# A change to a kernel

A Trainium2 kernel in Tile for eight cores. Each change is traced through the code before it is run; then its result is given, and at the end why.

## The inputs

From the reference program:

~~~python
D_MODEL = 1024
BATCH = 1
SEQ = 2048
DEPTH = 1
CHUNK = 64
SB_BLOCK = 128
PLE_DIM = 256
MIX_WIDTH = D_MODEL
SB_WIDTH = MIX_WIDTH // 2
ML_WIDTH = MIX_WIDTH - SB_WIDTH
SB_HEADS = 8
SB_HEAD_DIM = SB_WIDTH // SB_HEADS
ML_HEADS = 4
ML_HEAD_DIM = ML_WIDTH // ML_HEADS
CONV_K = 4
EPS = 1e-6
SPLIT_SIZES = (SB_WIDTH, SB_WIDTH, SB_WIDTH, SB_WIDTH, ML_WIDTH, ML_WIDTH, ML_WIDTH, ML_WIDTH, ML_WIDTH, ML_HEADS, ML_HEADS)
N_IN = 4 * SB_WIDTH + 5 * ML_WIDTH + 2 * ML_HEADS
kernel_name = 'hybrid_stickbreaking_mlstm_block'
_drawn_inputs = setup_float32
def setup_float32(seed: int = 0) -> dict:
    key = jax.random.key(0)
    ks = jax.random.split(key, 15)
    nrm = jax.random.normal
    f32 = jnp.float32
    return {
        'x': nrm(ks[0], (BATCH, SEQ, D_MODEL), f32),
        'p': nrm(ks[1], (DEPTH, BATCH, SEQ, PLE_DIM), f32),
        'pre_norm_w': 1.0 + 0.05 * nrm(ks[2], (DEPTH, D_MODEL), f32),
        'w_in': nrm(ks[3], (DEPTH, D_MODEL, N_IN), f32) * D_MODEL ** -0.5,
        'ml_conv_w': nrm(ks[4], (DEPTH, CONV_K, 2 * ML_WIDTH), f32) * CONV_K ** -0.5,
        'ml_conv_b': 0.02 * nrm(ks[5], (DEPTH, 2 * ML_WIDTH), f32),
        'ml_i_bias': 0.1 * nrm(ks[6], (DEPTH, ML_HEADS), f32),
        'ml_f_bias': jnp.linspace(3.0, 6.0, ML_HEADS, dtype=f32)[None, :] + 0.01 * nrm(ks[7], (DEPTH, ML_HEADS), f32),
        'sb_norm_w': 1.0 + 0.05 * nrm(ks[8], (DEPTH, SB_WIDTH), f32),
        'ml_norm_w': 1.0 + 0.05 * nrm(ks[9], (DEPTH, ML_WIDTH), f32),
        'w_out': nrm(ks[10], (DEPTH, MIX_WIDTH, D_MODEL), f32) * MIX_WIDTH ** -0.5,
        'post_norm_w': 1.0 + 0.05 * nrm(ks[11], (DEPTH, D_MODEL), f32),
        'ple_w_up': nrm(ks[12], (DEPTH, PLE_DIM, D_MODEL), f32) * PLE_DIM ** -0.5,
        'ple_w_gate': nrm(ks[13], (DEPTH, D_MODEL, D_MODEL), f32) * D_MODEL ** -0.5,
        'ple_b_gate': 0.02 * nrm(ks[14], (DEPTH, D_MODEL), f32),
    }
def setup_float32(seed=0):
    import zlib
    import numpy as np
    out = dict(_drawn_inputs(seed))
    spreads = {}
    factors = {'ml_conv_b': 5.754, 'ml_i_bias': 64.0, 'ple_b_gate': 22.889}
    for name, (base, spread) in spreads.items():
        noise = np.random.default_rng([zlib.crc32(name.encode()), seed]).standard_normal(out[name].shape)
        drawn = base * np.exp(spread * noise) if base else spread * noise
        out[name] = __import__('jax').numpy.asarray(drawn.astype(out[name].dtype))
    for name, factor in factors.items():
        out[name] = (out[name] * factor).astype(out[name].dtype)
    return out
def setup_inputs():
    return {k: jnp.asarray(v).astype(jnp.bfloat16) for k, v in setup_float32(0).items()}
~~~

## The kernel

This version passes the check below.

~~~python
import math
from contextlib import ExitStack
import concourse.bass as bass
from concourse import mybir
from concourse.libnrt import PhysicalAddress, get_dma_mask_from_physical, logical_to_physical_core_id
AF = mybir.ActivationFunctionType
ALU = mybir.AluOpType
AX = mybir.AxisListType
F32 = mybir.dt.float32
BF = mybir.dt.bfloat16
FH = mybir.dt.float16
EPS = 1e-6
GROUPS = [list(range(8))]
NOSYNC = mybir.DependencyInfo(mybir.DependencyClass.NoSync, mybir.DependencyReason.DATA)
def input_shard_spec():
    return {}
class ActOrder:
    SETS = {AF.Tanh: 0, AF.Exp: 0, AF.Softplus: 1}
    def __init__(self, tc):
        self.tc, self.nc = tc, tc.nc
        self.prev, self.cur, self.which = [], [], None
    def __call__(self, out, in_, func, **kw):
        inst = self.nc.scalar.activation(out, in_, func, **kw)
        s = self.SETS.get(func)
        if s is None:
            return inst
        if s != self.which:
            self.prev, self.cur, self.which = self.cur, [], s
        for p in self.prev:
            self.tc.add_manual_dep(inst.ins, p.ins.name, NOSYNC, reason="act table order")
        self.cur.append(inst)
        return inst
def kernel(tc, ins, outs):
    nc = tc.nc
    out = outs[0]
    x, w_in = ins["x"][0], ins["w_in"][0]
    act = ActOrder(tc)
    with ExitStack() as st:
        con = st.enter_context(tc.sbuf_pool(name="con", bufs=1))
        big = st.enter_context(tc.sbuf_pool(name="big", bufs=2))
        sb = st.enter_context(tc.sbuf_pool(name="sb", bufs=2))
        pj = st.enter_context(tc.psum_pool(name="pj", bufs=2))
        pz = st.enter_context(tc.psum_pool(name="pz", bufs=3))
        po_ = st.enter_context(tc.psum_pool(name="po", bufs=1))
        pm = st.enter_context(tc.psum_pool(name="pm", bufs=2))
        def bank(name):
            return pm.tile([128, 512], F32, tag="pm", name=name)
        def tbank(name):
            return pm.tile([128, 8, 128], BF, tag="pm", name=name)
        ENG = mybir.EngineType
        sched = tc.manual_schedule(engines={ENG.SP, ENG.Activation, ENG.DVE, ENG.Pool, ENG.PE})
        sched.__enter__()
        xt = {}
        def load_x(key, row):
            t = sb.tile([128, 1024], BF, tag="xt", bufs=5, name="xt")
            d = nc.sync.dma_start(out=t[:], in_=x[row, :])
            xt[key] = t
            return d
        for t in range(4):
            load_x(t, slice(128 * t, 128 * t + 128))
        pid = nc.sync.partition_id()
        par = pid % 2
        head = pid // 2
        prew = con.tile([128, 8], BF, name="prew")
        with nc.allow_non_contiguous_dma(reason="small per-channel vector"):
            nc.scalar.dma_start(out=prew[:], in_=ins["pre_norm_w"][0].rearrange("(k p) -> p k", p=128))
        wqk = con.tile([128, 8, 128], BF, name="wqk")
        wml = con.tile([128, 8, 128], BF, name="wml")
        wt = con.tile([128, 8, 322], BF, name="wt")
        def wsl(dst, off, n):
            nc.sync.dma_start(out=dst, in_=w_in[:, bass.ds(off, n)].rearrange("(k p) c -> p k c", p=128))
        wsl(wt[:, :, 0:64], pid * 64 + 1024, 64)
        wsl(wt[:, :, 64:128], pid * 64 + 3584, 64)
        wsl(wt[:, :, 128:192], pid * 64 + 1536, 64)
        wsl(wt[:, :, 192:256], pid * 64 + 4096, 64)
        wsl(wt[:, :, 258:322], pid * 64 + 3072, 64)
        with nc.allow_non_contiguous_dma(reason="two gate columns"):
            wsl(wt[:, :, 256:257], head + 4608, 1)
            wsl(wt[:, :, 257:258], head + 4612, 1)
        load_x("own", bass.ds(512 + pid * 128, 128))
        wsl(wml[:], par * 512 + head * 128 + 2048, 128)
        wsl(wqk[:, :, 0:64], pid * 64, 64)
        wsl(wqk[:, :, 64:128], pid * 64 + 512, 64)
        convw = con.tile([128, 4], BF, name="convw")
        convb = con.tile([128, 1], BF, name="convb")
        ifb = con.tile([128, 2], BF, name="ifb")
        choff = par * 512 + head * 128
        with nc.allow_non_contiguous_dma(reason="small per-channel vectors"):
            nc.sync.dma_start(out=ifb[:, 0:1], in_=ins["ml_i_bias"][0:1, bass.ds(head, 1)].to_broadcast([128, 1]))
            nc.sync.dma_start(out=ifb[:, 1:2], in_=ins["ml_f_bias"][0:1, bass.ds(head, 1)].to_broadcast([128, 1]))
            nc.sync.dma_start(out=convw[:], in_=ins["ml_conv_w"][0][:, bass.ds(choff, 128)].rearrange("j p -> p j"))
            nc.sync.dma_start(out=convb[:], in_=ins["ml_conv_b"][0:1, bass.ds(choff, 128)].rearrange("o p -> p o"))
        warm = con.tile([128, 1], F32, name="warm")
        nc.vector.memset(warm[:], 0.0)
        act(warm[:], warm[:], AF.Tanh)
        mhalf = con.tile([128, 4], F32, name="mhalf")
        nc.vector.memset(mhalf[:], -0.5)
        idb = con.tile([128, 128], BF, name="idb")
        idf = con.tile([128, 128], F32, name="idf")
        for t in (idb, idf):
            nc.gpsimd.memset(t[:], 0.0)
            nc.gpsimd.affine_select(out=t[:], in_=t[:], pattern=[[-1, 128]], compare_op=ALU.not_equal, fill=1.0, base=0, channel_multiplier=1)
        def rsqrt(ssq, n, w, tag="", bufs=2):
            p = ssq.shape[0]
            ms = sb.tile([p, w], F32, tag=f"ms{w}{tag}", name="ms", bufs=bufs)
            nc.vector.tensor_scalar(ms[:], ssq, 1.0 / n, EPS, op0=ALU.mult, op1=ALU.add)
            r = sb.tile([p, w], F32, tag=f"rs{w}{tag}", name="rs", bufs=bufs)
            nc.gpsimd.tensor_tensor(r[:], ms[:], mhalf[0:p, 0:w], ALU.pow)
            return r
        xL = big.tile([128, 2, 8, 512], BF, tag="big", name="xL")
        xG = big.tile([128, 8, 8, 128], BF, tag="big", name="xG")
        def norm_a(t):
            junk = sb.tile([128, 1024], BF, tag="junk", bufs=1, name="junk")
            ssq = sb.tile([128, 1], F32, tag="ssq", bufs=3, name="ssq")
            act(junk[:], t[:], AF.Square, accum_out=ssq[:])
            return t, rsqrt(ssq[:], 1024, 1, "x", 3)
        def norm_b(tr):
            t, r = tr
            u = sb.tile([128, 1024], BF, tag="r1k", bufs=2, name="u")
            nc.vector.tensor_scalar(u[:], t[:], r[:], None, op0=ALU.mult)
            tp = tbank("tp")
            for k in range(8):
                nc.tensor.transpose(tp[:, k, :], u[:, 128 * k : 128 * k + 128], idb[:])
            return tp
        def norm_c(tp, dst):
            nc.vector.tensor_copy(dst, tp[:])
        def fold(w, n):
            for k in range(8):
                nc.vector.tensor_scalar(w[:, k, :], w[:, k, :], prewf[:, k : k + 1], None, op0=ALU.mult)
        mine = sb.tile([128, 8, 128], BF, tag="t8", bufs=3, name="mine")
        dsts = [xL[:, 0, :, 128 * t : 128 * t + 128] for t in range(4)] + [mine[:]]
        keys = [0, 1, 2, 3, "own"]
        aa, bb_ = {}, {}
        prewf = con.tile([128, 8], F32, name="prewf")
        for step in range(7):
            if step < 5:
                aa[step] = norm_a(xt[keys[step]])
            if 1 <= step < 6:
                bb_[step - 1] = norm_b(aa[step - 1])
            if step >= 2:
                norm_c(bb_[step - 2], dsts[step - 2])
            if step == 1:
                nc.vector.tensor_copy(prewf[:], prew[:])
        fold(wt, 322)
        sched.__exit__(None, None, None)
        fold(wml, 128)
        fold(wqk, 128)
        with tc.collective(replica_groups=GROUPS, shared_outs=[xG[:]], sems=1) as cc:
            inc = cc.remote_dma_broadcast_einops(
                xG[:].rearrange("p r k t -> p r (k t)"), mine[:].rearrange("p k t -> p (k t)"),
                remote_sem=cc.sems[0], repeat="R p f -> S p R f")
            cc.wait_inc(cc.sems[0], inc, acquire=[xG[:]])
        def norm_T(t, dst):
            norm_c(norm_b(norm_a(t)), dst)
        mneg4 = con.tile([128, 4, 128], BF, name="mneg4")
        nc.gpsimd.memset(mneg4[:], 0.0)
        nc.gpsimd.affine_select(out=mneg4[:], in_=mneg4[:], pattern=[[0, 4], [1, 128]], compare_op=ALU.is_ge, fill=-30000.0, base=0, channel_multiplier=-1)
        mstr = con.tile([128, 128], BF, name="mstr")
        nc.gpsimd.memset(mstr[:], 0.0)
        nc.gpsimd.affine_select(out=mstr[:], in_=mstr[:], pattern=[[1, 128]], compare_op=ALU.is_gt, fill=-1e9, base=0, channel_multiplier=-1)
        all8 = con.tile([128, 128], FH, name="all8")
        nc.gpsimd.memset(all8[:], -8.0)
        tri8 = con.tile([128, 128], FH, name="tri8")
        nc.gpsimd.affine_select(out=tri8[:], in_=all8[:], pattern=[[-1, 128]], compare_op=ALU.is_ge, fill=0.0, base=0, channel_multiplier=1)
        sel = con.tile([96, 8], BF, name="sel")
        nc.gpsimd.memset(sel[:], 0.0)
        for g in range(3):
            nc.gpsimd.affine_select(out=sel[:], in_=sel[:], pattern=[[-1, 8]], compare_op=ALU.not_equal, fill=1.0, base=-32 * g, channel_multiplier=1)
        ones8 = con.tile([8, 128], F32, name="ones8")
        nc.vector.memset(ones8[:], 1.0)
        ones1b = con.tile([1, 128], BF, name="ones1b")
        nc.vector.memset(ones1b[:], 1.0)
        LNS = math.log(128 ** -0.5 / 4.0)
        xres = [con.tile([128, 1024], BF, name=f"xres{c}") for c in range(2)]
        ptok = [con.tile([128, 256], BF, name=f"ptok{c}") for c in range(2)]
        nwb = con.tile([128, 8, 128], BF, name="nwb")
        postw = con.tile([128, 1024], BF, name="postw")
        bg = con.tile([1, 1024], BF, name="bg")
        wu = con.tile([128, 2, 1024], BF, name="wu")
        SYNC = mybir.DependencyInfo(mybir.DependencyClass.Sync, mybir.DependencyReason.DATA)
        def late_x(after):
            for t in range(12, 16):
                d = load_x(t, slice(128 * t, 128 * t + 128))
                tc.add_manual_dep(d.ins, after.ins.name, SYNC, reason="late load")
        def late_loads(after):
            ds = []
            for c in range(2):
                ds.append(nc.sync.dma_start(out=xres[c][:], in_=x[bass.ds(c * 1024 + pid * 128, 128), :]))
                ds.append(nc.sync.dma_start(out=ptok[c][:], in_=ins["p"][0, 0][bass.ds(c * 1024 + pid * 128, 128), :]))
            ds.append(nc.sync.dma_start(out=wu[:], in_=ins["ple_w_up"][0].rearrange("(k p) c -> p k c", p=128)))
            for e, nm in enumerate(("sb_norm_w", "ml_norm_w")):
                ds.append(nc.sync.dma_start(out=nwb[:, :, 64 * e : 64 * e + 64], in_=ins[nm][0:1, :].rearrange("o (r p) -> o r p", p=64).to_broadcast([128, 8, 64])))
            ds.append(nc.sync.dma_start(out=postw[:], in_=ins["post_norm_w"][0:1, :].to_broadcast([128, 1024])))
            ds.append(nc.sync.dma_start(out=bg[:], in_=ins["ple_b_gate"][0:1, :]))
            for d in ds:
                tc.add_manual_dep(d.ins, after.ins.name, SYNC, reason="late load")
        qk = con.tile([128, 2048], BF, name="qk")
        dup = con.tile([128, 2048], BF, name="dup")
        mlT = con.tile([128, 2, 2048], BF, name="mlT")
        tok = con.tile([128, 16, 324], BF, name="tok")
        nc.gpsimd.memset(tok[:, :, 322:323], 1.0)
        gif = con.tile([128, 2, 16], F32, name="gif")
        gz = con.tile([128, 16, 128], BF, name="gz")
        go = con.tile([128, 16, 64], BF, name="go")
        cT = con.tile([128, 16], F32, name="cT")
        eg = con.tile([128, 4, 16], F32, name="eg")
        DT = con.tile([128, 16, 128], BF, name="DT")
        msg = [con.tile([128, 8, 65], F32, name=f"msg{c}") for c in range(2)]
        rcv = [con.tile([128, 8, 65], F32, name=f"rcv{c}") for c in range(2)]
        fin = [con.tile([128, 1024], BF, name=f"fin{c}") for c in range(2)]
        C32 = con.tile([128, 65], F32, name="C32")
        nc.gpsimd.memset(C32[:], 0.0)
        m0 = con.tile([1, 1], F32, name="m0")
        nc.gpsimd.memset(m0[:], 0.0)
        rawprev = [None]
        def inproj(p):
            ts_ = slice(512 * p, 512 * p + 512)
            if p in (0, 3):
                rhs = lambda k: xL[:, p // 3, k, :]
                lhs = lambda q, k: xL[:, p // 3, k, 128 * q : 128 * q + 128]
            else:
                rhs = lambda k: xG[:, 4 * (p - 1) : 4 * p, k, :]
                lhs = lambda q, k: xG[:, 4 * (p - 1) + q, k, :]
            def features():
                ps = pj.tile([128, 512], F32, tag="pj", name="ps")
                for k in range(8):
                    nc.tensor.matmul(ps[:], wml[:, k, :], rhs(k), start=(k == 0), stop=(k == 7))
                raw = sb.tile([128, 515], BF, tag="raw", name="raw")
                if p == 0:
                    nc.gpsimd.memset(raw[:, 0:3], 0.0)
                else:
                    nc.gpsimd.tensor_copy(raw[:, 0:3], rawprev[0][:, 512:515])
                rawprev[0] = raw
                nc.scalar.copy(raw[:, 3:515], ps[:])
                acc = sb.tile([128, 512], F32, tag="acc", name="acc")
                nc.vector.tensor_scalar(acc[:], raw[:, 0:512], convw[:, 0:1], convb[:], op0=ALU.mult, op1=ALU.add)
                for j in range(1, 4):
                    nc.vector.scalar_tensor_tensor(acc[:], raw[:, j : j + 512], convw[:, j : j + 1], acc[:], op0=ALU.mult, op1=ALU.add)
                sg = sb.tile([128, 512], BF, tag="sg", name="sg")
                act(sg[:], acc[:], AF.Tanh, scale=0.5)
                mlm = sb.tile([128, 512], BF, tag="mlm", name="mlm", bufs=1)
                nc.vector.scalar_tensor_tensor(mlm[:], sg[:], 1.0, acc[:], op0=ALU.add, op1=ALU.mult)
                gat = sb.tile([128, 8, 512], BF, tag="gat", name="gat")
                with tc.collective(replica_groups=GROUPS, shared_outs=[gat[:]], sems=1) as cc:
                    inc = cc.remote_dma_broadcast_einops(gat[:], mlm[:], remote_sem=cc.sems[0], repeat="R p f -> S p R f")
                    cc.wait_inc(cc.sems[0], inc, acquire=[gat[:]])
                nc.sync.dma_start(out=mlT[:, :, ts_], in_=gat[:, bass.ds(head * 2, 2), :])
                ps = pj.tile([128, 512], F32, tag="pj", name="ps")
                for k in range(8):
                    nc.tensor.matmul(ps[:], wqk[:, k, :], rhs(k), start=(k == 0), stop=(k == 7))
                last = nc.scalar.copy(qk[:, ts_], ps[:])
                nc.sync.dma_start(out=dup[0:64, ts_], in_=qk[64:128, ts_])
                nc.sync.dma_start(out=dup[64:128, ts_], in_=qk[0:64, ts_])
                return last
            def tokens():
                for q in range(4):
                    i = 4 * p + q
                    ps = pj.tile([128, 512], F32, tag="pj", name="ps")
                    for k in range(8):
                        nc.tensor.matmul(ps[:, 0:322], lhs(q, k), wt[:, k, :], start=(k == 0), stop=(k == 7))
                    nc.vector.tensor_copy(tok[:, i, 0:322], ps[:, 0:322])
                    nc.vector.tensor_tensor(gif[:, :, i], ps[:, 256:258], ifb[:], ALU.add)
                g4 = slice(4 * p, 4 * p + 4)
                th = sb.tile([128, 4, 192], BF, tag="th", name="th")
                act(th[:], tok[:, g4, 64:256], AF.Tanh, scale=0.5)
                nc.gpsimd.tensor_scalar(go[:, g4, :], th[:, :, 0:64], 1.0, None, op0=ALU.add)
                nc.vector.scalar_tensor_tensor(gz[:, g4, :], th[:, :, 64:192], 1.0, tok[:, g4, 128:256], op0=ALU.add, op1=ALU.mult)
            if p == 0:
                tokens()
                return features()
            last = features()
            tokens()
            return last
        def gates_pre(h):
            i8 = slice(8 * h, 8 * h + 8)
            tp = bank("tp")
            for g in range(2):
                nc.tensor.transpose(tp[0:8, 128 * g : 128 * g + 128], gif[:, g, i8], idf[:])
            sp = sb.tile([8, 128], F32, tag="sp8", name="sp", bufs=1)
            act(sp[:], tp[0:8, 128:256], AF.Softplus, scale=-1.0)
            ig = sb.tile([8, 128], F32, tag="ig", name="ig", bufs=1)
            nc.vector.tensor_copy(ig[:], tp[0:8, 0:128])
            return sp, ig
        def gates(h, sp, ig):
            i8 = slice(8 * h, 8 * h + 8)
            nB = sb.tile([8, 128], F32, tag="nB", name="nB", bufs=1)
            nc.vector.tensor_tensor_scan(nB[:], ones8[:], sp[:], 0.0, op0=ALU.mult, op1=ALU.add)
            trio = sb.tile([8, 3, 128], F32, tag="trio", name="trio", bufs=1)
            c = trio[:, 0, :]
            nc.vector.tensor_add(c, ig[:], nB[:])
            Mx = sb.tile([8, 128], F32, tag="Mx", name="Mx", bufs=1)
            nc.vector.tensor_tensor_scan(Mx[:], c, c, -1e30, op0=ALU.max, op1=ALU.max)
            rp = bank("rp")
            nc.tensor.transpose(rp[0:1, 0:8], Mx[:, 127:128], idf[0:8, 0:8])
            nc.tensor.transpose(rp[0:1, 8:16], nB[:, 127:128], idf[0:8, 0:8])
            rows = sb.tile([1, 2, 8], F32, tag="rows", name="rows", bufs=1)
            nc.vector.tensor_copy(rows[:].rearrange("p a b -> p (a b)"), rp[0:1, 0:16])
            mrow = sb.tile([1, 9], F32, tag="mrow", name="mrow", bufs=1)
            nc.vector.tensor_copy(mrow[:, 0:1], m0[:])
            nc.vector.tensor_tensor_scan(mrow[:, 1:9], rows[:, 0, :], rows[:, 1, :], m0[:], op0=ALU.max, op1=ALU.subtract)
            mn = sb.tile([1, 16], F32, tag="mn", name="mn", bufs=1)
            nc.vector.tensor_copy(mn[:, 0:8], mrow[:, 0:8])
            nc.vector.tensor_tensor(mn[:, 8:16], mrow[:, 0:8], rows[:, 0, :], ALU.max)
            nc.vector.tensor_copy(m0[:], mrow[:, 8:9])
            bp = bank("bp")
            nc.tensor.matmul(bp[:, 0:16], ones8[0:1, :], mn[:], start=True, stop=True)
            nc.tensor.matmul(bp[0:8, 16:17], mn[:, 0:8], ones8[0:1, 0:1], start=True, stop=True)
            mB = sb.tile([128, 17], F32, tag="mB", name="mB", bufs=1)
            nc.vector.tensor_copy(mB[:, 0:16], bp[:, 0:16])
            nc.vector.tensor_copy(mB[0:8, 16:17], bp[0:8, 16:17])
            N = trio[:, 1, :]
            nc.vector.tensor_scalar(N, Mx[:], mB[0:8, 16:17], None, op0=ALU.max)
            nc.vector.tensor_sub(trio[:, 2, :], nB[:], N)
            parts = []
            for nm, s0, mul, add in (("pN", N, -1.0, 0.0), ("pc", c, 1.0, LNS)):
                f = sb.tile([8, 128], F32, tag="f" + nm, name="f" + nm, bufs=1)
                nc.vector.tensor_scalar(f[:], s0, mul, add, op0=ALU.mult, op1=ALU.add)
                pp = sb.tile([96, 128], BF, tag=nm, name=nm, bufs=1)
                nc.gpsimd.memset(pp[:], 0.0)
                for g in range(3):
                    nc.vector.tensor_copy(pp[32 * g : 32 * g + 8, :], f[:])
                    if g < 2:
                        nc.vector.tensor_sub(f[:], f[:], pp[32 * g : 32 * g + 8, :])
                parts.append(pp)
            cp = bank("cp")
            for g in range(3):
                nc.tensor.transpose(cp[:, 8 * g : 8 * g + 8], trio[:, g, :], idf[0:8, 0:8])
            nc.vector.tensor_scalar(cT[:, i8], cp[:, 0:8], LNS, None, op0=ALU.add)
            ev = sb.tile([128, 4, 8], F32, tag="ev", name="ev", bufs=1)
            nc.vector.tensor_sub(ev[:, 0, :], mB[:, 0:8], cp[:, 8:16])
            nc.vector.tensor_copy(ev[:, 1, :], cp[:, 16:24])
            nc.vector.tensor_sub(ev[:, 2, :], cT[:, i8], mB[:, 8:16])
            nc.vector.tensor_sub(ev[:, 3, :], mB[:, 0:8], mB[:, 8:16])
            act(eg[:, :, i8], ev[:], AF.Exp)
            for g in range(2):
                dp = bank("dp")
                nc.tensor.matmul(dp[:], idb[:], mneg4[:].rearrange("p a b -> p (a b)"), start=True, stop=False)
                for j in range(4):
                    i = 4 * g + j
                    js = slice(128 * j, 128 * j + 128)
                    nc.tensor.matmul(dp[:, js], sel[:, i : i + 1].to_broadcast([96, 128]), parts[0][:], start=False, stop=False)
                    nc.tensor.matmul(dp[:, js], parts[1][:], sel[:, i : i + 1].to_broadcast([96, 128]), start=False, stop=(j == 3))
                act(DT[:, 8 * h + 4 * g : 8 * h + 4 * g + 4, :].rearrange("p a b -> p (a b)"), dp[:], AF.Exp)
        def ml_group(g, m):
            i4 = slice(4 * g, 4 * g + 4)
            q4 = slice((4 * g) % 8, (4 * g) % 8 + 4)
            t0 = 512 * g
            qT = lambda j: mlT[:, 0, t0 + 128 * j : t0 + 128 * j + 128]
            kT = lambda j: mlT[:, 1, t0 + 128 * j : t0 + 128 * j + 128]
            tp = tbank("tp")
            for j in range(4):
                nc.tensor.transpose(tp[:, j, :], kT(j), idb[:])
            kt = sb.tile([128, 4, 128], BF, tag="kt", name="kt", bufs=1)
            nc.scalar.copy(kt[:], tp[:, 0:4, :])
            s = bank("s")
            for j in range(4):
                nc.tensor.matmul(s[:, 128 * j : 128 * j + 128], kT(j), qT(j), start=True, stop=True)
            W = sb.tile([128, 4, 128], BF, tag="W", name="W", bufs=1)
            nc.vector.tensor_mul(W[:].rearrange("p a b -> p (a b)"), s[:], DT[:, i4, :].rearrange("p a b -> p (a b)"))
            vw = sb.tile([128, 4, 65], BF, tag="vw", name="vw", bufs=1)
            nc.gpsimd.tensor_tensor(vw[:], tok[:, i4, 258:323], eg[:, 2, i4].unsqueeze(2).to_broadcast([128, 4, 65]), ALU.mult)
            cp = bank("cp")
            for j in range(4):
                nc.tensor.matmul(cp[:, 65 * j : 65 * j + 65], kt[:, j, :], vw[:, j, :], start=True, stop=True)
            Cb = sb.tile([128, 4, 65], BF, tag="Cb", name="Cb", bufs=1)
            for j in range(4):
                i = 4 * g + j
                nc.gpsimd.tensor_copy(Cb[:, j, :], C32[:])
                nc.vector.scalar_tensor_tensor(C32[:], C32[:], eg[:, 3, i : i + 1], cp[:, 65 * j : 65 * j + 65], op0=ALU.mult, op1=ALU.add)
            ni = bank("ni")
            for j in range(4):
                nc.tensor.matmul(ni[:, 65 * j : 65 * j + 65], qT(j), Cb[:, j, :], start=True, stop=True)
            num = sb.tile([128, 4, 65], F32, tag="num", name="num", bufs=1)
            v4 = lambda b: b[:, 0:260].rearrange("p (a b) -> p a b", a=4)
            nc.vector.tensor_tensor(num[:], v4(ni), eg[:, 0, i4].unsqueeze(2).to_broadcast([128, 4, 65]), ALU.mult)
            n = bank("n")
            for j in range(4):
                nc.tensor.matmul(n[:, 65 * j : 65 * j + 65], W[:, j, :], tok[:, 4 * g + j, 258:323], start=True, stop=True)
            nc.vector.tensor_tensor(num[:], num[:], v4(n), ALU.add)
            den = sb.tile([128, 4], F32, tag="den", name="den", bufs=1)
            nc.vector.scalar_tensor_tensor(den[:], num[:, :, 64], -1.0, eg[:, 1, i4], op0=ALU.mult, op1=ALU.max)
            nc.vector.tensor_tensor(den[:], den[:], num[:, :, 64], ALU.max)
            rd = sb.tile([128, 4], F32, tag="rd", name="rd", bufs=1)
            nc.vector.reciprocal(rd[:], den[:])
            hg = sb.tile([128, 4, 64], F32, tag="hg", name="hg", bufs=1)
            nc.gpsimd.tensor_tensor(hg[:], go[:, i4, :], rd[:].unsqueeze(2).to_broadcast([128, 4, 64]), ALU.mult)
            hh = sb.tile([128, 4, 64], F32, tag="hh", name="hh", bufs=1)
            nc.gpsimd.tensor_tensor(hh[:], num[:, :, 0:64], hg[:], ALU.mult)
            nc.gpsimd.tensor_tensor(hg[:], hh[:], hh[:], ALU.mult)
            nc.vector.tensor_reduce(m[:, q4, 64:65], hg[:], AX.X, ALU.add)
            mb = m[:].rearrange("p r f -> p (r f)").bitcast(BF).rearrange("p (r f) -> p r f", r=8)
            nc.gpsimd.tensor_tensor(mb[:, q4, 64:128], hh[:], gz[:, i4, 64:128], ALU.mult)
        def zpair(s, b, last):
            zs = []
            for bb in (b, b - 1):
                c0 = 128 * max(0, bb - 4 * s)
                z = pz.tile([128, 512], F32, tag="z", name="z")
                if bb >= 4 * s:
                    nc.tensor.matmul(z[:, c0 : c0 + 128], idb[:], mstr[:], start=True, stop=False)
                zs.append((bb, c0, z))
            for e, (bb, c0, z) in enumerate(zs):
                ks = slice(128 * bb, 128 * bb + 128)
                diag = bb >= 4 * s
                for c1, c2 in ((c0 + 128, 512), (c0, c0 + 128)) if diag else ((0, 512),):
                    if c1 == c2:
                        continue
                    qs = slice(512 * s + c1, 512 * s + c2)
                    lh, rh = (dup[0:64, ks], qk[0:64, qs]) if e == 0 else (qk[64:128, ks], dup[64:128, qs])
                    nc.tensor.matmul(z[:, c1:c2], lh, rh, start=not diag, stop=last and c1 in (0, c0))
            return zs
        def sb_keep(s):
            spt = sb.tile([128, 12 + 4 * (s % 2), 512], FH, tag=f"spt{s % 2}", name="spt", bufs=1)
            nc.gpsimd.memset(spt[:, 4 * s + 3, 256:384], 0.0)
            for b in range(4 * s + 3, 0, -2):
                for bb, c0, z in zpair(s, b, True):
                    act(spt[:, bb, c0:512], z[:, c0:512], AF.Softplus, scale=0.125)
            return spt
        def sb_attend(s, spt, m):
            o = po_.tile([128, 4, 64], F32, tag="o", name="o")
            R = None
            for b in range(4 * s + 3, 0, -2):
                for bb, c0, z in zpair(s, b, False):
                    r0 = min(512, c0 + 128) if bb >= 4 * s else 0
                    if bb == 4 * s + 2:
                        R = spt[:, bb + 1, :]
                    elif bb < 4 * s + 2:
                        Rn = sb.tile([128, 512], FH, tag="R", bufs=3, name="R")
                        nc.vector.tensor_tensor(Rn[:, r0:512], spt[:, bb + 1, r0:512], R[:, r0:512], ALU.add)
                        if bb >= 4 * s:
                            nc.gpsimd.memset(Rn[:, r0 - 128 : r0], 0.0)
                        R = Rn[:]
                    if bb < 4 * s + 3:
                        nc.tensor.matmul(z[:, r0:512], all8[:], R[:, r0:512], start=False, stop=False)
                    nc.tensor.matmul(z[:, c0:512], tri8[:], spt[:, bb, c0:512], start=False, stop=True)
                    aT = sb.tile([128, 512], BF, tag="aT", bufs=3, name="aT")
                    act(aT[:, c0:512], z[:, c0:512], AF.Exp, scale=0.125)
                    for j in range(c0 // 128, 4):
                        nc.tensor.matmul(o[:, j, :], aT[:, 128 * j : 128 * j + 128], tok[:, bb, 0:64], start=(bb == 4 * s + 3), stop=(bb == 0 and j == 3))
            i4 = slice(4 * s, 4 * s + 4)
            q4 = slice((4 * s) % 8, (4 * s) % 8 + 4)
            sq = sb.tile([128, 4, 64], F32, tag="on", name="sq", bufs=1)
            act(sq[:], o[:], AF.Square)
            ssq = sb.tile([128, 4], F32, tag="ssq4", name="ssq", bufs=1)
            nc.vector.tensor_reduce(ssq[:].unsqueeze(2), sq[:], AX.X, ALU.add)
            r = rsqrt(ssq[:], 64, 4, "s")
            on = sb.tile([128, 4, 64], F32, tag="on", name="on", bufs=1)
            nc.vector.tensor_tensor(on[:], o[:], r[:].unsqueeze(2).to_broadcast([128, 4, 64]), ALU.mult)
            mb = m[:].rearrange("p r f -> p (r f)").bitcast(BF).rearrange("p (r f) -> p r f", r=8)
            nc.vector.tensor_tensor(mb[:, q4, 0:64], on[:], gz[:, i4, 0:64], ALU.mult)
        def exchange(c):
            with tc.collective(replica_groups=GROUPS, shared_outs=[rcv[c][:]], sems=1) as cc:
                inc = cc.remote_dma_broadcast_einops(rcv[c][:], msg[c][:], remote_sem=cc.sems[0], rearrange="R p S f -> S p R f")
                cc.wait_inc(cc.sems[0], inc, acquire=[rcv[c][:]])
        pT = [con.tile([128, 2, 128], BF, name=f"pT{c}") for c in range(2)]
        def ple_T(c):
            tp = tbank("tp")
            for k in range(2):
                nc.tensor.transpose(tp[:, k, :], ptok[c][:, 128 * k : 128 * k + 128], idb[:])
            nc.vector.tensor_scalar(pT[c][:], tp[:, 0:2, :], 0.5, None, op0=ALU.mult)
        def tail(c, wo, wg):
            y = rcv[c]
            yb = y[:].rearrange("p r f -> p (r f)").bitcast(BF).rearrange("p (r f) -> p r f", r=8)
            sq = sb.tile([128, 4], F32, tag="sq4", name="sq4")
            yq = y[:].rearrange("p (h two) f -> p h two f", two=2)
            nc.vector.tensor_add(sq[:], yq[:, :, 0, 64], yq[:, :, 1, 64])
            r4 = rsqrt(sq[:], 512, 4, "t")
            yn = sb.tile([128, 8, 128], BF, tag="t8", bufs=3, name="yn")
            nc.vector.tensor_mul(yn[:, :, 0:64], yb[:, :, 0:64], nwb[:, :, 0:64])
            for h in range(4):
                hh = slice(2 * h, 2 * h + 2)
                nc.vector.scalar_tensor_tensor(yn[:, hh, 64:128], yb[:, hh, 64:128], r4[:, h : h + 1], nwb[:, hh, 64:128], op0=ALU.mult, op1=ALU.mult)
            yT = sb.tile([128, 8, 128], BF, tag="t8", bufs=3, name="yT")
            tp = tbank("tp")
            for k in range(8):
                nc.tensor.transpose(tp[:, k, :], yn[:, k, :], idb[:])
            nc.scalar.copy(yT[:, 0:4], tp[:, 0:4])
            nc.vector.tensor_copy(yT[:, 4:8], tp[:, 4:8])
            po = [pj.tile([128, 512], F32, tag="pj", name="po") for _ in range(2)]
            ssq = sb.tile([128, 2], F32, tag="ssqo", name="ssqo")
            for h in range(2):
                for k in range(8):
                    nc.tensor.matmul(po[h][:], yT[:, k, :], wo[:, k, 512 * h : 512 * h + 512], start=(k == 0), stop=(k == 7))
                junk = sb.tile([128, 1024], BF, tag="junk", bufs=1, name="junk")
                act(junk[:, 0:512], po[h][:], AF.Square, accum_out=ssq[:, h : h + 1])
            s1 = sb.tile([128, 1], F32, tag="s1", name="s1")
            nc.vector.tensor_add(s1[:], ssq[:, 0:1], ssq[:, 1:2])
            r = rsqrt(s1[:], 1024, 1, "t")
            hf = [sb.tile([128, 512], F32, tag="xt", bufs=5, name="hf") for _ in range(2)]
            hb = sb.tile([128, 1024], BF, tag="r1k", bufs=2, name="hb")
            hT = sb.tile([128, 8, 128], BF, tag="t8", bufs=3, name="hT")
            tp = tbank("tp")
            for h in range(2):
                hs = slice(512 * h, 512 * h + 512)
                nc.vector.scalar_tensor_tensor(hf[h][:], po[h][:], r[:], postw[:, hs], op0=ALU.mult, op1=ALU.mult)
                nc.vector.tensor_add(hf[h][:], hf[h][:], xres[c][:, hs])
                nc.scalar.copy(hb[:, hs], hf[h][:])
                for k in range(4 * h, 4 * h + 4):
                    nc.tensor.transpose(tp[:, k, :], hb[:, 128 * k : 128 * k + 128], idb[:])
            nc.scalar.copy(hT[:, 0:4], tp[:, 0:4])
            nc.vector.tensor_copy(hT[:, 4:8], tp[:, 4:8])
            for h in range(2):
                hs = slice(512 * h, 512 * h + 512)
                pg = pj.tile([128, 512], F32, tag="pj", name="pg")
                nc.tensor.matmul(pg[:], ones1b[:], bg[:, hs], start=True, stop=False)
                for k in range(8):
                    nc.tensor.matmul(pg[:], hT[:, k, :], wg[:, k, hs], start=False, stop=(k == 7))
                g = sb.tile([128, 512], BF, tag="sg", name="g")
                act(g[:], pg[:], AF.Tanh, scale=0.5)
                pu = pz.tile([128, 512], F32, tag="z", name="pu")
                for k in range(2):
                    nc.tensor.matmul(pu[:], pT[c][:, k, :], wu[:, k, hs], start=(k == 0), stop=(k == 1))
                t = sb.tile([128, 512], F32, tag="acc", name="t")
                nc.vector.scalar_tensor_tensor(t[:], g[:], 1.0, pu[:], op0=ALU.add, op1=ALU.mult)
                nc.vector.tensor_add(fin[c][:, hs], t[:], hf[h][:])
        def output_all(c):
            for h in range(2):
                hs = slice(512 * h, 512 * h + 512)
                og = sb.tile([128, 8, 512], BF, tag="gat", name="og")
                with tc.collective(replica_groups=GROUPS, shared_outs=[og[:]], sems=1) as cc:
                    inc = cc.remote_dma_broadcast_einops(og[:], fin[c][:, hs], remote_sem=cc.sems[0], repeat="R p f -> S p R f")
                    cc.wait_inc(cc.sems[0], inc, acquire=[og[:]])
                nc.sync.dma_start(out=out[0, 1024 * c : 1024 * c + 1024, hs].rearrange("(r p) f -> p r f", p=128), in_=og[:])
        PIECES = (slice(0, 512), slice(512, 1024))
        def output_rank0(c):
            og = [sb.tile([128, 8, 512], BF, tag="gat", name="og") for _ in PIECES]
            rows = out[0, 1024 * c : 1024 * c + 1024, :]
            with tc.collective(replica_groups=GROUPS, shared_outs=[o[:] for o in og], sems=len(PIECES)) as cc:
                for arm in tc.SwitchCoreId([mybir.EngineType.Pool]):
                    rank = arm.logical % 8
                    root = logical_to_physical_core_id(arm.logical - rank, arm.node_id_4, trn_type="TRN2")
                    mask = lambda phys: get_dma_mask_from_physical(phys, root)
                    if rank:
                        to = PhysicalAddress.from_phys(root, node_id=arm.node_id_4)
                        for o, sem, hs in zip(og, cc.sems, PIECES):
                            cc.remote_dma(o[:, rank, :], fin[c][:, hs], remote_sem=sem, pid=to.pnc, routing_id=to.rid, dma_engine_mask=mask(arm.pa.phys))
                    else:
                        total = 0
                        for r in range(1, 8):
                            total += bin(mask(logical_to_physical_core_id(arm.logical + r, arm.node_id_4, trn_type="TRN2"))).count("1")
                        cc.wait_entry_barrier(synchronizes=[o[:] for o in og])
                        for hs in PIECES:
                            nc.gpsimd.dma_start(out=rows[0:128, hs], in_=fin[c][:, hs])
                        for o, sem, hs in zip(og, cc.sems, PIECES):
                            cc.wait_inc(sem, total, acquire=[o[:]])
                            nc.gpsimd.dma_start(out=rows[128:1024, hs].rearrange("(r p) f -> p r f", p=128), in_=o[:, 1:8, :])
        last = inproj(0)
        late_x(last)
        sp = sb_keep(0)
        last = inproj(1)
        late_loads(last)
        nc.gpsimd.tensor_scalar(nwb[:, :, 0:64], nwb[:, :, 0:64], 0.5, None, op0=ALU.mult)
        nc.gpsimd.tensor_scalar(nwb[:, :, 64:128], nwb[:, :, 64:128], 0.25, None, op0=ALU.mult)
        for t in range(12, 16):
            norm_T(xt[t], xL[:, 1, :, 128 * (t - 12) : 128 * (t - 12) + 128])
        gp = gates_pre(0)
        sp1 = sb_keep(1)
        gates(0, *gp)
        sb_attend(0, sp, msg[0])
        ml_group(0, msg[0])
        inproj(2)
        sp = sb_keep(2)
        sb_attend(1, sp1, msg[0])
        ml_group(1, msg[0])
        exchange(0)
        inproj(3)
        for c in range(2):
            ple_T(c)
        wo = big.tile([128, 8, 1024], BF, tag="big", name="wo")
        nc.sync.dma_start(out=wo[0:64], in_=ins["w_out"][0][0:512, :].rearrange("(r p) c -> p r c", p=64))
        nc.sync.dma_start(out=wo[64:128], in_=ins["w_out"][0][512:1024, :].rearrange("(r p) c -> p r c", p=64))
        wg = big.tile([128, 8, 1024], BF, tag="big", name="wg")
        nc.sync.dma_start(out=wg[:], in_=ins["ple_w_gate"][0].rearrange("(k p) c -> p k c", p=128))
        gp = gates_pre(1)
        sp1 = sb_keep(3)
        gates(1, *gp)
        sb_attend(2, sp, msg[1])
        ml_group(2, msg[1])
        tail(0, wo, wg)
        output_all(0)
        sb_attend(3, sp1, msg[1])
        ml_group(3, msg[1])
        exchange(1)
        tail(1, wo, wg)
        output_rank0(1)
~~~

## The check

Each version is built for the chip and then run in the instruction-level simulator with its race detector on. The run must end, and the outputs must be finite and agree with the reference within bounds. A version can fail by a data race, a semaphore race, a deadlock, NaN or inf, wrong values, a read of memory that it has not written, or a refusal by the build. The simulator fills memory that was never written with NaN and refuses most reads of bytes that still belong to an earlier tile. Tile gives a tile its slot at its first write; tiles of one tag take their slots in the order in which the code first writes them, while other ready work may be reordered; a deadlock over slots is found when the kernel is built. The race detector takes semaphore waits and drains, with what follows from them, as order. Queue order serves between TensorE's matmuls and transposes, except in the row-tile case below; on another engine it does not order a compute instruction's write after an earlier compute instruction's read, whatever the distance. It also counts as data races, when nothing orders them, two engines on one PSUM bank and 32-partition quadrant, reads included; two matmuls from different row tiles of one tiling mode into one bank and quadrant; and two Pool instructions in which different Q7 cores both read or both write the same 16 partitions, the cores being counted from each operand's start partition. A wait on an engine's compute instruction covers its earlier compute instructions. Most reads of SBUF or PSUM bytes last written under another tensor's name are refused, padding included.

## Change 1, to the kernel above

~~~diff
--- before.py
+++ after.py
@@ -127,7 +127,7 @@
         def fold(w, n):
             for k in range(8):
                 nc.vector.tensor_scalar(w[:, k, :], w[:, k, :], prewf[:, k : k + 1], None, op0=ALU.mult)
-        mine = sb.tile([128, 8, 128], BF, tag="t8", bufs=3, name="mine")
+        mine = sb.tile([128, 8, 128], BF, tag="t8", bufs=2, name="mine")
         dsts = [xL[:, 0, :, 128 * t : 128 * t + 128] for t in range(4)] + [mine[:]]
         keys = [0, 1, 2, 3, "own"]
         aa, bb_ = {}, {}
@@ -173,7 +173,7 @@
         LNS = math.log(128 ** -0.5 / 4.0)
         xres = [con.tile([128, 1024], BF, name=f"xres{c}") for c in range(2)]
         ptok = [con.tile([128, 256], BF, name=f"ptok{c}") for c in range(2)]
-        nwb = con.tile([128, 8, 128], BF, name="nwb")
+        nwb = con.tile([128, 1024], BF, name="nwb")
         postw = con.tile([128, 1024], BF, name="postw")
         bg = con.tile([1, 1024], BF, name="bg")
         wu = con.tile([128, 2, 1024], BF, name="wu")
@@ -189,7 +189,7 @@
                 ds.append(nc.sync.dma_start(out=ptok[c][:], in_=ins["p"][0, 0][bass.ds(c * 1024 + pid * 128, 128), :]))
             ds.append(nc.sync.dma_start(out=wu[:], in_=ins["ple_w_up"][0].rearrange("(k p) c -> p k c", p=128)))
             for e, nm in enumerate(("sb_norm_w", "ml_norm_w")):
-                ds.append(nc.sync.dma_start(out=nwb[:, :, 64 * e : 64 * e + 64], in_=ins[nm][0:1, :].rearrange("o (r p) -> o r p", p=64).to_broadcast([128, 8, 64])))
+                ds.append(nc.sync.dma_start(out=nwb[:, 512 * e : 512 * e + 512], in_=ins[nm][0:1, :].to_broadcast([128, 512])))
             ds.append(nc.sync.dma_start(out=postw[:], in_=ins["post_norm_w"][0:1, :].to_broadcast([128, 1024])))
             ds.append(nc.sync.dma_start(out=bg[:], in_=ins["ple_b_gate"][0:1, :]))
             for d in ds:
@@ -205,8 +205,12 @@
         cT = con.tile([128, 16], F32, name="cT")
         eg = con.tile([128, 4, 16], F32, name="eg")
         DT = con.tile([128, 16, 128], BF, name="DT")
-        msg = [con.tile([128, 8, 65], F32, name=f"msg{c}") for c in range(2)]
-        rcv = [con.tile([128, 8, 65], F32, name=f"rcv{c}") for c in range(2)]
+        msgS = [con.tile([128, 8, 64], BF, name=f"msgS{c}") for c in range(2)]
+        rcvS = [con.tile([128, 8, 64], BF, name=f"rcvS{c}") for c in range(2)]
+        msgM = [con.tile([128, 8, 33], F32, name=f"msgM{c}") for c in range(2)]
+        rcvM = [con.tile([128, 8, 33], F32, name=f"rcvM{c}") for c in range(2)]
+        def bf_view(m):
+            return m[:].rearrange("p r f -> p (r f)").bitcast(BF).rearrange("p (r f) -> p r f", r=8)
         fin = [con.tile([128, 1024], BF, name=f"fin{c}") for c in range(2)]
         C32 = con.tile([128, 65], F32, name="C32")
         nc.gpsimd.memset(C32[:], 0.0)
@@ -365,7 +369,7 @@
             Cb = sb.tile([128, 4, 65], BF, tag="Cb", name="Cb", bufs=1)
             for j in range(4):
                 i = 4 * g + j
-                nc.gpsimd.tensor_copy(Cb[:, j, :], C32[:])
+                nc.vector.tensor_copy(Cb[:, j, :], C32[:])
                 nc.vector.scalar_tensor_tensor(C32[:], C32[:], eg[:, 3, i : i + 1], cp[:, 65 * j : 65 * j + 65], op0=ALU.mult, op1=ALU.add)
             ni = bank("ni")
             for j in range(4):
@@ -387,9 +391,8 @@
             hh = sb.tile([128, 4, 64], F32, tag="hh", name="hh", bufs=1)
             nc.gpsimd.tensor_tensor(hh[:], num[:, :, 0:64], hg[:], ALU.mult)
             nc.gpsimd.tensor_tensor(hg[:], hh[:], hh[:], ALU.mult)
-            nc.vector.tensor_reduce(m[:, q4, 64:65], hg[:], AX.X, ALU.add)
-            mb = m[:].rearrange("p r f -> p (r f)").bitcast(BF).rearrange("p (r f) -> p r f", r=8)
-            nc.gpsimd.tensor_tensor(mb[:, q4, 64:128], hh[:], gz[:, i4, 64:128], ALU.mult)
+            nc.vector.tensor_reduce(m[:, q4, 32:33], hg[:], AX.X, ALU.add)
+            nc.gpsimd.tensor_tensor(bf_view(m)[:, q4, 0:64], hh[:], gz[:, i4, 64:128], ALU.mult)
         def zpair(s, b, last):
             zs = []
             for bb in (b, b - 1):
@@ -445,70 +448,79 @@
             r = rsqrt(ssq[:], 64, 4, "s")
             on = sb.tile([128, 4, 64], F32, tag="on", name="on", bufs=1)
             nc.vector.tensor_tensor(on[:], o[:], r[:].unsqueeze(2).to_broadcast([128, 4, 64]), ALU.mult)
-            mb = m[:].rearrange("p r f -> p (r f)").bitcast(BF).rearrange("p (r f) -> p r f", r=8)
-            nc.vector.tensor_tensor(mb[:, q4, 0:64], on[:], gz[:, i4, 0:64], ALU.mult)
-        def exchange(c):
-            with tc.collective(replica_groups=GROUPS, shared_outs=[rcv[c][:]], sems=1) as cc:
-                inc = cc.remote_dma_broadcast_einops(rcv[c][:], msg[c][:], remote_sem=cc.sems[0], rearrange="R p S f -> S p R f")
-                cc.wait_inc(cc.sems[0], inc, acquire=[rcv[c][:]])
+            nc.vector.tensor_tensor(m[:, q4, :], on[:], gz[:, i4, 0:64], ALU.mult)
+        def exchange(src, dst):
+            with tc.collective(replica_groups=GROUPS, shared_outs=[dst[:]], sems=1) as cc:
+                inc = cc.remote_dma_broadcast_einops(dst[:], src[:], remote_sem=cc.sems[0], rearrange="R p S f -> S p R f")
+                cc.wait_inc(cc.sems[0], inc, acquire=[dst[:]])
         pT = [con.tile([128, 2, 128], BF, name=f"pT{c}") for c in range(2)]
         def ple_T(c):
             tp = tbank("tp")
             for k in range(2):
                 nc.tensor.transpose(tp[:, k, :], ptok[c][:, 128 * k : 128 * k + 128], idb[:])
             nc.vector.tensor_scalar(pT[c][:], tp[:, 0:2, :], 0.5, None, op0=ALU.mult)
-        def tail(c, wo, wg):
-            y = rcv[c]
-            yb = y[:].rearrange("p r f -> p (r f)").bitcast(BF).rearrange("p (r f) -> p r f", r=8)
+        def tail_ml(c, wo):
+            y = rcvM[c]
             sq = sb.tile([128, 4], F32, tag="sq4", name="sq4")
             yq = y[:].rearrange("p (h two) f -> p h two f", two=2)
-            nc.vector.tensor_add(sq[:], yq[:, :, 0, 64], yq[:, :, 1, 64])
+            nc.vector.tensor_add(sq[:], yq[:, :, 0, 32], yq[:, :, 1, 32])
             r4 = rsqrt(sq[:], 512, 4, "t")
-            yn = sb.tile([128, 8, 128], BF, tag="t8", bufs=3, name="yn")
-            nc.vector.tensor_mul(yn[:, :, 0:64], yb[:, :, 0:64], nwb[:, :, 0:64])
+            yn = sb.tile([128, 4, 128], BF, tag="yn", name="yn")
             for h in range(4):
-                hh = slice(2 * h, 2 * h + 2)
-                nc.vector.scalar_tensor_tensor(yn[:, hh, 64:128], yb[:, hh, 64:128], r4[:, h : h + 1], nwb[:, hh, 64:128], op0=ALU.mult, op1=ALU.mult)
-            yT = sb.tile([128, 8, 128], BF, tag="t8", bufs=3, name="yT")
+                nc.vector.scalar_tensor_tensor(
+                    yn[:, h, :].rearrange("p (two f) -> p two f", two=2), bf_view(y)[:, 2 * h : 2 * h + 2, 0:64], r4[:, h : h + 1],
+                    nwb[:, 512 + 128 * h : 640 + 128 * h].rearrange("p (two f) -> p two f", two=2), op0=ALU.mult, op1=ALU.mult)
+            yT = sb.tile([128, 4, 128], BF, tag="yT", name="yT")
             tp = tbank("tp")
-            for k in range(8):
+            for k in range(4):
                 nc.tensor.transpose(tp[:, k, :], yn[:, k, :], idb[:])
-            nc.scalar.copy(yT[:, 0:4], tp[:, 0:4])
-            nc.vector.tensor_copy(yT[:, 4:8], tp[:, 4:8])
+            nc.scalar.copy(yT[:], tp[:, 0:4])
             po = [pj.tile([128, 512], F32, tag="pj", name="po") for _ in range(2)]
+            for h in range(2):
+                for k in range(4):
+                    nc.tensor.matmul(po[h][:], yT[:, k, :], wo[:, 4 + k, 512 * h : 512 * h + 512], start=(k == 0), stop=False)
+            return po
+        def tail(c, po, wo, wg):
+            yn = sb.tile([128, 512], BF, tag="yn", name="yn")
+            nc.vector.tensor_mul(yn[:], rcvS[c][:].rearrange("p r f -> p (r f)"), nwb[:, 0:512])
+            yT = sb.tile([128, 4, 128], BF, tag="yT", name="yT")
+            tp = tbank("tp")
+            for k in range(4):
+                nc.tensor.transpose(tp[:, k, :], yn[:, 128 * k : 128 * k + 128], idb[:])
+            nc.vector.tensor_copy(yT[:], tp[:, 0:4])
             ssq = sb.tile([128, 2], F32, tag="ssqo", name="ssqo")
             for h in range(2):
-                for k in range(8):
-                    nc.tensor.matmul(po[h][:], yT[:, k, :], wo[:, k, 512 * h : 512 * h + 512], start=(k == 0), stop=(k == 7))
+                for k in range(4):
+                    nc.tensor.matmul(po[h][:], yT[:, k, :], wo[:, k, 512 * h : 512 * h + 512], start=False, stop=(k == 3))
                 junk = sb.tile([128, 1024], BF, tag="junk", bufs=1, name="junk")
                 act(junk[:, 0:512], po[h][:], AF.Square, accum_out=ssq[:, h : h + 1])
             s1 = sb.tile([128, 1], F32, tag="s1", name="s1")
             nc.vector.tensor_add(s1[:], ssq[:, 0:1], ssq[:, 1:2])
             r = rsqrt(s1[:], 1024, 1, "t")
             hf = [sb.tile([128, 512], F32, tag="xt", bufs=5, name="hf") for _ in range(2)]
-            hb = sb.tile([128, 1024], BF, tag="r1k", bufs=2, name="hb")
-            hT = sb.tile([128, 8, 128], BF, tag="t8", bufs=3, name="hT")
+            hT = sb.tile([128, 8, 128], BF, tag="t8", bufs=2, name="hT")
             tp = tbank("tp")
             for h in range(2):
                 hs = slice(512 * h, 512 * h + 512)
-                nc.vector.scalar_tensor_tensor(hf[h][:], po[h][:], r[:], postw[:, hs], op0=ALU.mult, op1=ALU.mult)
-                nc.vector.tensor_add(hf[h][:], hf[h][:], xres[c][:, hs])
-                nc.scalar.copy(hb[:, hs], hf[h][:])
-                for k in range(4 * h, 4 * h + 4):
-                    nc.tensor.transpose(tp[:, k, :], hb[:, 128 * k : 128 * k + 128], idb[:])
-            nc.scalar.copy(hT[:, 0:4], tp[:, 0:4])
-            nc.vector.tensor_copy(hT[:, 4:8], tp[:, 4:8])
+                pn = sb.tile([128, 512], F32, tag="acc", name="pn")
+                nc.vector.scalar_tensor_tensor(pn[:], po[h][:], r[:], postw[:, hs], op0=ALU.mult, op1=ALU.mult)
+                hb = sb.tile([128, 512], BF, tag="hb", name="hb")
+                nc.vector.tensor_add(hb[:], pn[:], xres[c][:, hs])
+                nc.gpsimd.tensor_add(hf[h][:], pn[:], xres[c][:, hs])
+                for k in range(4):
+                    nc.tensor.transpose(tp[:, 4 * h + k, :], hb[:, 128 * k : 128 * k + 128], idb[:])
+                nc.scalar.copy(hT[:, 4 * h : 4 * h + 4], tp[:, 4 * h : 4 * h + 4])
             for h in range(2):
                 hs = slice(512 * h, 512 * h + 512)
+                pu = pz.tile([128, 512], F32, tag="z", name="pu")
+                for k in range(2):
+                    nc.tensor.matmul(pu[:], pT[c][:, k, :], wu[:, k, hs], start=(k == 0), stop=(k == 1))
                 pg = pj.tile([128, 512], F32, tag="pj", name="pg")
                 nc.tensor.matmul(pg[:], ones1b[:], bg[:, hs], start=True, stop=False)
                 for k in range(8):
                     nc.tensor.matmul(pg[:], hT[:, k, :], wg[:, k, hs], start=False, stop=(k == 7))
                 g = sb.tile([128, 512], BF, tag="sg", name="g")
                 act(g[:], pg[:], AF.Tanh, scale=0.5)
-                pu = pz.tile([128, 512], F32, tag="z", name="pu")
-                for k in range(2):
-                    nc.tensor.matmul(pu[:], pT[c][:, k, :], wu[:, k, hs], start=(k == 0), stop=(k == 1))
                 t = sb.tile([128, 512], F32, tag="acc", name="t")
                 nc.vector.scalar_tensor_tensor(t[:], g[:], 1.0, pu[:], op0=ALU.add, op1=ALU.mult)
                 nc.vector.tensor_add(fin[c][:, hs], t[:], hf[h][:])
@@ -545,40 +557,43 @@
                             nc.gpsimd.dma_start(out=rows[128:1024, hs].rearrange("(r p) f -> p r f", p=128), in_=o[:, 1:8, :])
         last = inproj(0)
         late_x(last)
-        sp = sb_keep(0)
         last = inproj(1)
         late_loads(last)
-        nc.gpsimd.tensor_scalar(nwb[:, :, 0:64], nwb[:, :, 0:64], 0.5, None, op0=ALU.mult)
-        nc.gpsimd.tensor_scalar(nwb[:, :, 64:128], nwb[:, :, 64:128], 0.25, None, op0=ALU.mult)
+        nc.gpsimd.tensor_scalar(nwb[:, 0:512], nwb[:, 0:512], 0.5, None, op0=ALU.mult)
+        nc.gpsimd.tensor_scalar(nwb[:, 512:1024], nwb[:, 512:1024], 0.25, None, op0=ALU.mult)
+        gp = gates_pre(0)
+        sp0, sp1 = sb_keep(0), sb_keep(1)
+        gates(0, *gp)
+        ml_group(0, msgM[0])
+        ml_group(1, msgM[0])
+        exchange(msgM[0], rcvM[0])
+        sb_attend(0, sp0, msgS[0])
         for t in range(12, 16):
             norm_T(xt[t], xL[:, 1, :, 128 * (t - 12) : 128 * (t - 12) + 128])
-        gp = gates_pre(0)
-        sp1 = sb_keep(1)
-        gates(0, *gp)
-        sb_attend(0, sp, msg[0])
-        ml_group(0, msg[0])
         inproj(2)
-        sp = sb_keep(2)
-        sb_attend(1, sp1, msg[0])
-        ml_group(1, msg[0])
-        exchange(0)
+        sp2 = sb_keep(2)
+        sb_attend(1, sp1, msgS[0])
+        exchange(msgS[0], rcvS[0])
         inproj(3)
         for c in range(2):
             ple_T(c)
         wo = big.tile([128, 8, 1024], BF, tag="big", name="wo")
-        nc.sync.dma_start(out=wo[0:64], in_=ins["w_out"][0][0:512, :].rearrange("(r p) c -> p r c", p=64))
-        nc.sync.dma_start(out=wo[64:128], in_=ins["w_out"][0][512:1024, :].rearrange("(r p) c -> p r c", p=64))
+        for h in range(2):
+            nc.sync.dma_start(out=wo[:, 4 * h : 4 * h + 4], in_=ins["w_out"][0][512 * h : 512 * h + 512, :].rearrange("(k p) c -> p k c", p=128))
         wg = big.tile([128, 8, 1024], BF, tag="big", name="wg")
-        nc.sync.dma_start(out=wg[:], in_=ins["ple_w_gate"][0].rearrange("(k p) c -> p k c", p=128))
+        for h in range(2):
+            nc.sync.dma_start(out=wg[:, :, 512 * h : 512 * h + 512], in_=ins["ple_w_gate"][0][:, 512 * h : 512 * h + 512].rearrange("(k p) c -> p k c", p=128))
+        sb_attend(2, sp2, msgS[1])
         gp = gates_pre(1)
-        sp1 = sb_keep(3)
+        sp3 = sb_keep(3)
         gates(1, *gp)
-        sb_attend(2, sp, msg[1])
-        ml_group(2, msg[1])
-        tail(0, wo, wg)
+        tail(0, tail_ml(0, wo), wo, wg)
         output_all(0)
-        sb_attend(3, sp1, msg[1])
-        ml_group(3, msg[1])
-        exchange(1)
-        tail(1, wo, wg)
+        ml_group(2, msgM[1])
+        ml_group(3, msgM[1])
+        exchange(msgM[1], rcvM[1])
+        po = tail_ml(1, wo)
+        sb_attend(3, sp3, msgS[1])
+        exchange(msgS[1], rcvS[1])
+        tail(1, po, wo, wg)
         output_rank0(1)
~~~

### Trace

1. The diff, in order:
   - `mine`: tag `t8` goes from bufs=3 to 2.
   - `nwb` becomes flat [128,1024], loaded by two contiguous broadcasts.
   - `msg`/`rcv` split into `msgS`/`rcvS` (BF [128,8,64]) and `msgM`/`rcvM` (F32 [128,8,33]), with `bf_view`.
   - The `Cb` copy moves from Pool to VectorE.
   - `ml_group` writes its sums at float 32 and its bf16 values at 0:64.
   - `sb_attend` writes `m` directly, and `exchange` takes a source and destination.
   - `tail` splits into `tail_ml` and `tail`, with new tags `yn`, `yT`, `hb` (bufs=2), `pn` in `acc`, and `gpsimd.tensor_add` into `hf`. `pu` moves ahead of `pg`.
   - The main sequence is reordered, and `wo`/`wg` load in halves.

2. Message layout. 33 floats are 66 bf16 per rank. `bf_view(m)[:, q4, 0:64]` covers floats 0 to 31, and `m[:, q4, 32:33]` covers float 32. For g=0, `q4` is 0:4; for g=1, 4:8; g=2 and 3 repeat this in `msgM[1]`. Every byte that `exchange` sends is therefore written under its own name. `msgS` gets `m[:, q4, :]` for s=0 and 1, likewise complete. The receiver reads index 32 and `bf_view(y)[:, 2h:2h+2, 0:64]`, which agrees.

3. Channel order. Rank r owns ML channels 64r to 64r+63. In `tail_ml`, h=0 joins ranks 0 and 1 into channels 0 to 127 with `nwb[:, 512:640]`; h=3 uses `nwb[:, 896:1024]`. `wo[:, 4+k]` holds rows 512+128k+p, which matches `yT[:, k, :]`. The stickbreaking half pairs `rcvS` flattened to 512 with `nwb[:, 0:512]` and `wo[:, k]`. The scaling of 0.5 and 0.25 lands on the same halves. Values agree.

4. Does the split accumulation lose its partial sum? `po[h]` starts with `start=(k == 0)` in `tail_ml` and ends with `start=False, stop=(k == 3)` in `tail`. Each `po[h]` is a full 2 KiB bank in `pj`, and nothing else in `pj` is allocated between `tail_ml(1, wo)` and `tail(1, po, wo, wg)`: `sb_attend` uses `pz` and `po_`. No other start flag touches those two banks, so the sum survives.

5. Slots in code order. `pj` has two: both `po`, then `pg` twice, after `po` was read by the `pn` lines. `pm` holds one `tp` across the `hT` loop. `z` holds `pu` with no other live pair. `sp0` and `sp1` use tags `spt0` and `spt1`; `sb_keep(2)` follows `sb_attend(0)`, and `sb_keep(3)` follows `sb_attend(1)`. `acc` takes pn, pn, t, t. `gp` is used up by `gates` before the next `gates_pre`. Each tile's last reader precedes the writer that needs its slot, so code order itself is a feasible schedule. The activation dependencies also point backward only.

6. Bank use in `tail`: the ACT copy of `tp[:, 0:4]` and the later TensorE transposes into `tp[:, 4:8]` share one bank. Both belong to one tensor, where Tile serialises two engines on one bank. No collision follows.

7. Engines. `nc.gpsimd.tensor_add(hf[h][:], pn[:], xres[c][:, hs])` has three SBUF operands, legal for Pool. `pn` reads one PSUM input on VectorE. The `Cb` copy and the `C32` update are now both on VectorE, a write after a read; Tile records that dependency and emits the wait.

8. Space, in bytes per partition, padded to 32. The change removes one `t8` slot (2048) and adds `yn` 2x1024, `yT` 2x1024, `hb` 2x1024 (6144). `msg`+`rcv` was 4x2080=8320; now it is 4x1024+4x1056=8320. `r1k` remains for `u`. Net growth is 4096, so the total has to be formed.

9. Pool `con`, after the change. Weights and small constants: prew 32, wqk 2048, wml 2048, wt 5152, five small ones 160, idb/idf 768, prewf 32, together 10240. Masks: 1024+3x256+32+512+256=2592, giving 12832. Late loads: xres 4096, ptok 1024, nwb, postw and bg 6144, wu 4096, giving 28192. qk, dup 8192, mlT 8192, tok 10368, gif 128, gz 4096, go 2048, cT 64, eg 256, DT 4096 give 65632. Messages 8320, fin 4096, C32 288, m0 32, pT 1024 give 79392. Pool `big`: 2x16384=32768, giving 112160.

10. Pool `sb`. xt 10240, rsqrt tags 576, junk 2048, ssq 96, r1k 4096, t8 4096: 21152. raw 2112, acc 4096, sg 2048, mlm 1024, gat 16384, th 3072: 49888. Gate tiles: sp8, ig, nB, Mx 2048, trio 1536, rows/mrow/mn/mB 288, fpN/fpc 1024, pN/pc 512, ev 128: 55424. `ml_group`: kt, W 2048, vw, Cb 1088, num 1056, den, rd 64, hg, hh 2048: 61728. spt0 12288 and spt1 16384: 90400. R and aT 6144, on 1024, ssq4/sq4/ssqo/s1 224: 97792. yn, yT, hb 6144: 103936.

11. Total: 112160+103936=216096. The Trainium skill's SBUF page gives 224 KiB active per partition less 16 KiB of DMA-descriptor scratch, about 208 KiB, or 212992. The excess is 3104 bytes. Before the change the same sum is 212000, which fits with 992 to spare and is consistent with the passing version. All three pools stay open on one `ExitStack`, and every tag reserves its full bufs, so nothing is given back that could absorb the growth.

12. Weighing. Layout, accumulation, slots and engine legality close. The remaining finding is the space total: it is met at build time, before any simulation, and on every schedule. The doubt is the word "about" on the limit. The forecast is a refusal by the build for lack of SBUF space.

Verdict before the run: the build refuses it (chance of passing: 20 in 100).

### Result

The version was refused by the build.

~~~text
ValueError: Not enough space for pool "sb" with 101.5 kb per partition, max_allocated=0 in MemoryType.SB. There was 98.3125 kb per partition left
Pool allocated at kernel.py:54
~~~

## Trying a fix

Steps 8 to 11 found this: step 10's 103936 bytes for `sb` are the message's 101.5 kb, against 98.3125 kb (100672) left. A repair must free 3264 bytes. Moving `yn` and `hb` into the two existing `r1k` slots frees 4096 and keeps double buffering.

~~~diff
--- before.py
+++ after.py
@@ -466,5 +466,5 @@
             nc.vector.tensor_add(sq[:], yq[:, :, 0, 32], yq[:, :, 1, 32])
             r4 = rsqrt(sq[:], 512, 4, "t")
-            yn = sb.tile([128, 4, 128], BF, tag="yn", name="yn")
+            yn = sb.tile([128, 4, 128], BF, tag="r1k", bufs=2, name="yn")
             for h in range(4):
                 nc.vector.scalar_tensor_tensor(
@@ -482,5 +482,5 @@
             return po
         def tail(c, po, wo, wg):
-            yn = sb.tile([128, 512], BF, tag="yn", name="yn")
+            yn = sb.tile([128, 512], BF, tag="r1k", bufs=2, name="yn")
             nc.vector.tensor_mul(yn[:], rcvS[c][:].rearrange("p r f -> p (r f)"), nwb[:, 0:512])
             yT = sb.tile([128, 4, 128], BF, tag="yT", name="yT")
@@ -505,5 +505,5 @@
                 pn = sb.tile([128, 512], F32, tag="acc", name="pn")
                 nc.vector.scalar_tensor_tensor(pn[:], po[h][:], r[:], postw[:, hs], op0=ALU.mult, op1=ALU.mult)
-                hb = sb.tile([128, 512], BF, tag="hb", name="hb")
+                hb = sb.tile([128, 512], BF, tag="r1k", bufs=2, name="hb")
                 nc.vector.tensor_add(hb[:], pn[:], xres[c][:, hs])
                 nc.gpsimd.tensor_add(hf[h][:], pn[:], xres[c][:, hs])
~~~

`sb` falls to 99840 bytes, 97.5 kb, leaving 832 bytes spare. Every `u` precedes the first `yn` in code; each `yn` or `hb` is written in full and ends at its transposes, so the shared tag adds no slot cycle. The refusal came before scheduling and simulation, so a race or deadlock from the reordered main sequence, or a refusal of another new line, could still show. The traced values and accumulation favour passing. Chance of passing: 83 in 100.

The patched version passed the check.

The run confirms that `sb` fits and that the reordered sequence and shared `r1k` slots pass the check; the patched version was not run on a chip. The patch cures the fault for the check. It gives up separate slot pairs: `yn` and `hb` now rotate through one pair, so less overlap is possible between them. `yT` keeps its own two slots. The three hunks ran only together.

## Why change 1 failed

The deciding rule comes from the code and the message: a tag reserves its full `bufs` of its largest tile, and "con" and "big", opened first on the same `ExitStack`, remain held. Before the change "sb" needed 99840 bytes, which fitted with 832 to spare, because `hb` used the `r1k` slots, and `yn` and `yT` those of `t8`.

On a chip. The build refuses this version, so no program exists and nothing reaches a chip.

The trace in hindsight. The right cause was reached: step 8 found the growth, and steps 9 to 11 decided it.

Step 11 is false in two numbers. "The excess is 3104 bytes": it is 3264. "992 to spare": it is 832. Both rest on 212992 from the Trainium skill's "about 208 KiB". With the trace's 112160 for "con" and "big", the message's remainder implies 212832, 160 bytes less; no printed line explains those 160.

The refusal settles the doubt over "about". Most of what steps 2 to 7 conclude could not be tested on the refused version; the patched version, which alters only the tags of `yn` and `hb`, passed with it.

To carry over. When a change adds tags, raises `bufs` or enlarges a tag's largest tile while the space is nearly full, add the padded size of the largest tile times `bufs` for every tag. Compare the net growth over all open pools with the bytes spare in the passing version, and treat a total close to the approximate usable size as undecided.
